# A change to a kernel

A Trainium2 kernel in Tile. Each change is traced through the code before it is run; then its result is given, and at the end why.

## The inputs

From the reference program:

~~~python
D_MODEL = 1024
BATCH = 1
SEQ = 512
DEPTH = 2
GRID_W = 64
CTX_LEN = 256
N_BRANCH = 4
BRANCH_W = D_MODEL // 2
HEAD_DIM = 64
A_HEADS = BRANCH_W // HEAD_DIM
A_KV = 2
W_HEADS = BRANCH_W // HEAD_DIM
W_KV = 2
WINDOW = 128
Q_BLOCK = 128
B_GROUPS = 4
B_GROUP_W = BRANCH_W // B_GROUPS
CHUNK = 128
M_HEADS = 4
M_HD = BRANCH_W // M_HEADS
M_CHUNK = 128
CONV_W = 3
ROPE_THETA = 10000.0
EPS = 1e-6
IN_LAYOUT = (
    ('a_q', A_HEADS * HEAD_DIM), ('a_k', A_KV * HEAD_DIM), ('a_v', A_KV * HEAD_DIM), ('a_gate', BRANCH_W),
    ('w_q', W_HEADS * HEAD_DIM), ('w_k', W_KV * HEAD_DIM), ('w_v', W_KV * HEAD_DIM), ('w_gate', BRANCH_W),
    ('g_u', BRANCH_W), ('g_v', BRANCH_W), ('g_gate', BRANCH_W),
    ('m_qkv', 3 * BRANCH_W), ('m_i', 2 * M_HEADS), ('m_f', 2 * M_HEADS), ('m_o', BRANCH_W), ('m_gate', BRANCH_W),
    ('merge', N_BRANCH * D_MODEL),
)
D_IN = sum(size for _, size in IN_LAYOUT)
kernel_name = 'hybrid_prefix_dit_block'
def setup_inputs(seed: int = 0) -> dict:
    key = jax.random.key(seed)
    ks = jax.random.split(key, 24)
    f32 = jnp.float32
    def nrm(k, shape, s):
        return jax.random.normal(k, shape, f32) * s
    return {
        'x': nrm(ks[0], (BATCH, SEQ, D_MODEL), 1.0),
        'c': nrm(ks[1], (BATCH, D_MODEL), 1.0),
        'ctx': nrm(ks[2], (BATCH, CTX_LEN, D_MODEL), 1.0),
        'c_ctx': nrm(ks[3], (D_MODEL,), 1.0),
        'w_mod': nrm(ks[4], (DEPTH, D_MODEL, 3 * D_MODEL), 0.2 * D_MODEL ** -0.5),
        'b_mod': nrm(ks[5], (DEPTH, 3 * D_MODEL), 0.02),
        'g_pre': 1.0 + nrm(ks[6], (DEPTH, D_MODEL), 0.02),
        'g_post': 1.0 + nrm(ks[7], (DEPTH, D_MODEL), 0.02),
        'w_in': nrm(ks[8], (DEPTH, D_MODEL, D_IN), D_MODEL ** -0.5),
        'a_q_norm': 1.0 + nrm(ks[9], (DEPTH, HEAD_DIM), 0.02),
        'a_k_norm': 1.0 + nrm(ks[10], (DEPTH, HEAD_DIM), 0.02),
        'w_sink': nrm(ks[11], (DEPTH, W_HEADS), 0.5),
        'sg_ln_g': 1.0 + nrm(ks[12], (DEPTH, BRANCH_W), 0.02),
        'sg_ln_b': nrm(ks[13], (DEPTH, BRANCH_W), 0.02),
        'sg_w': nrm(ks[14], (DEPTH, B_GROUPS, CHUNK, CHUNK), CHUNK ** -0.5),
        'sg_b': 1.0 + nrm(ks[15], (DEPTH, B_GROUPS, CHUNK), 0.1),
        'm_conv': nrm(ks[16], (DEPTH, CONV_W, 3 * BRANCH_W), CONV_W ** -0.5),
        'm_b_i': nrm(ks[17], (DEPTH, 2, M_HEADS), 0.1),
        'm_b_f': jnp.linspace(3.0, 6.0, M_HEADS, dtype=f32) + nrm(ks[18], (DEPTH, 2, M_HEADS), 0.1),
        'm_norm': 1.0 + nrm(ks[19], (DEPTH, BRANCH_W), 0.02),
        'w_branch': nrm(ks[20], (DEPTH, N_BRANCH, BRANCH_W, D_MODEL), BRANCH_W ** -0.5),
        'w_out': nrm(ks[21], (DEPTH, D_MODEL, D_MODEL), D_MODEL ** -0.5),
    }
def setup_inputs(seed=0):
    import zlib
    import numpy as np
    out = dict(_drawn_inputs(seed))
    spreads = {}
    factors = {'ctx': 4.364,
     'c_ctx': 4.592,
     'g_pre': 8.0,
     'g_post': 8.0,
     'a_q_norm': 8.0,
     'a_k_norm': 8.0,
     'w_sink': 8.0,
     'sg_ln_g': 8.0,
     'sg_ln_b': 8.0,
     'sg_b': 5.68,
     'm_b_i': 8.0,
     'm_norm': 8.0}
    for name, (base, spread) in spreads.items():
        noise = np.random.default_rng([zlib.crc32(name.encode()), seed]).standard_normal(out[name].shape)
        drawn = base * np.exp(spread * noise) if base else spread * noise
        out[name] = jnp.asarray(drawn.astype(out[name].dtype))
    for name, factor in factors.items():
        out[name] = (out[name] * factor).astype(out[name].dtype)
    return out
~~~

## The kernel

This version passes the check below. Parts that the changes do not touch are left out, as marked.

~~~python
from contextlib import ExitStack
import numpy as np
import concourse.bass as bass
import concourse.tile as tile
from concourse import mybir
from concourse._compat import with_exitstack
F32 = mybir.dt.float32
F32R = mybir.dt.float32r
AF = mybir.ActivationFunctionType
ALU = mybir.AluOpType
AX = mybir.AxisListType
PSUM = bass.MemoryType.PSUM
DRAM = bass.MemoryType.DRAM
D = 1024
KT = 8
XT = 4
NT = 6
NTOK = 768
SEQ = 512
EPS = 1e-6
NEG = -1.0e30
UW = 2176
def _in_units():
    r = lambda a, n: list(range(a, a + n))
    units = {}
    units["a_kv"] = r(512, 256) + r(5632, 16)
    units["a_q0"] = r(0, 256)
    units["a_q1"] = r(256, 256)
    units["w_kv"] = r(1792, 256)
    units["w_q0"] = r(1280, 256)
    units["w_q1"] = r(1536, 256)
    q, k, v = 4096, 4608, 5120
    order = []
    for h in range(4):
        order += [q + 128 * h, k + 128 * h, v + 128 * h]
    for i in range(6):
        units[f"m{i}"] = r(order[2 * i], 128) + r(order[2 * i + 1], 128)
    for i in range(2):
        units[f"m_o{i}"] = r(5648 + 256 * i, 256)
        units[f"g_v{i}"] = r(3072 + 256 * i, 256)
        units[f"g_u{i}"] = r(2560 + 256 * i, 256)
    for b, o in enumerate((768, 2048, 3584, 6160)):
        for i in range(2):
            units[f"gate{b}_{i}"] = r(o + 256 * i, 256)
    return units
IN_UNITS = _in_units()
UNIT_POS = {n: i for i, n in enumerate([n for n in IN_UNITS if n != "a_kv"])}
MERGE0 = 6672
OFF = 250
NEXT_AT = (0,1)
PP_FROM = 1
RATIO = ((1.5, 1.3, 1.5), (1.2, 0.4, 1.5))
LAGS = ((1,2),(2,2),(1,1))
LEAD = (4,6)
LAG = 26.0
SIDE_UNITS = ([(0, i) for i in range(8, 12)] + [(1, i) for i in range(8)], [(1, i) for i in range(8, 12)])
SIDE_FROM = (30, 10)
SIDE_RATE = (0.8, 0.6)
SIDE_K = 1
AFTER = {(0, 6): "g_v0", (0, 7): "g_v1", (2, 0): "g_u0", (2, 3): "g_u1"}
FILL_ORDER = (
    "w_kv w_q0 gate0_0 m0 m1 a_q1 m2 m3 m_o0 gate0_1 w_q1 t0_2 m4 gate1_0 t2_3 gate1_1 gate2_0 t3_3 t0_0 t2_0 gate2_1 t1_1 t1_0 gate3_0 m_o1 m5 t0_3 t1_3 t2_1 t0_1 t3_1 gate3_1 t1_2",
    "a_q1 m0 w_kv gate0_0 w_q0 m1 m2 g_v0 m3 w_q1 t1_1 m4 m_o0 gate0_1 t1_2 g_v1 t3_0 t0_2 m_o1 gate1_0 m5 t2_2 t0_3 g_u0 g_u1 gate1_1 t3_2 t2_0 gate2_0 gate2_1 t3_3 gate3_0 t3_1 gate3_1 t0_1 t1_3")
FIRST1 = (("x",1),("kv",4),("q",2),("kv",9),("w",1),("q",9))
FIRST0 = (("kv", 3), ("q", 3), ("kv", 9), ("w", 1), ("q", 9))
SPOTS = [{} if "g_v0" in f.split() else AFTER for f in FILL_ORDER]
GROUPS = (((4, 5, 0, 1), (2, 3)), ((0, 1), (2, 3)))
EARLY = [(l, int(n[1]), int(n[3])) for l in range(2) for n in FILL_ORDER[l].split() if n[0] == "t"]
WHOLE = [(l, b, j) for l in range(2) for b in range(4) for j in range(KT) if (l, b, j // 2) not in EARLY]
@with_exitstack
def tile_hybrid_block(ctx, tc, A, out):
    nc = tc.nc
    sy, act, dve, pool, pe = nc.sync, nc.scalar, nc.vector, nc.gpsimd, nc.tensor
    const = ctx.enter_context(tc.tile_pool(name="const", bufs=1))
    xtp = ctx.enter_context(tc.tile_pool(name="xt", bufs=1))
    wp = ctx.enter_context(tc.tile_pool(name="w", bufs=2))
    bigp = ctx.enter_context(tc.tile_pool(name="big", bufs=4))
    mp = ctx.enter_context(tc.tile_pool(name="m", bufs=8))
    vp = ctx.enter_context(tc.tile_pool(name="v", bufs=2))
    tp = ctx.enter_context(tc.tile_pool(name="t", bufs=2))
    yp = ctx.enter_context(tc.tile_pool(name="y", bufs=8))
    ps_s = ctx.enter_context(tc.tile_pool(name="ps_s", bufs=2, space=PSUM))
    ps_b = ctx.enter_context(tc.tile_pool(name="ps_b", bufs=1, space=PSUM))
    ps_d = ctx.enter_context(tc.tile_pool(name="ps_d", bufs=3, space=PSUM))
    dp = ctx.enter_context(tc.tile_pool(name="dram", bufs=1, space=DRAM))
    def S():
        return ps_s.tile([128, 1024], F32, tag="s", name="s")
    def B():
        return ps_b.tile([128, 512], F32, tag="b", name="b")
    def DB():
        return ps_d.tile([128, 512], F32, tag="d", name="d")
    def BIG(shape, dt=F32):
        return bigp.tile(shape, dt, tag="big", name="big")
    def M(n=768, dt=F32):
        return mp.tile([128, n], dt, tag="m", name="m")
    def V6(shape, dt=F32):
        return vp.tile(shape, dt, tag="v", name="v")
    def T1():
        return tp.tile([128, 256], F32, tag="t1", name="t1", bufs=7)
    def ST():
        return tp.tile([128, 512], F32, tag="st", name="st", bufs=3)
    def XS(p=128, n=256):
        return tp.tile([p, n], F32, tag="xs", name="xs", bufs=4)
    def YD(n):
        return yp.tile([128, n], F32, tag="yd", name="yd")
    def YX(n):
        return yp.tile([128, n], F32, tag="yx", name="yx", bufs=12)
    def G48(n=48):
        return yp.tile([128, n], F32, tag="g", name="g", bufs=3)
    def v3(ap, k):
        return ap.rearrange("p (k n) -> p k n", k=k)
    def bc(ap, shape):
        return ap.to_broadcast(shape)
    def rd(ap):
        return ap.bitcast(F32)
    def ctile(name, shape):
        return const.tile(shape, F32, tag=name, name=name)
    cT = const.tile([128, KT, 2], F32, tag="cT", name="cT")
    act.dma_start(out=cT, in_=A["c_both"])
    cth = const.tile([128, KT, 2], F32, tag="cth", name="cth")
# ... lines 121 to 123 left out
    dve.tensor_scalar(cH, cT, 0.5, None, op0=ALU.mult)
    id_raw = ST()[:, :128]
    act.dma_start(out=id_raw, in_=A["c_ident"])
    ident_r = const.tile([128, 128], F32R, tag="ident", name="ident")
    dve.tensor_copy(ident_r, id_raw)
    ident = rd(ident_r)
    sel = ctile("sel", [128, 2])
    cP = XS().rearrange("p (k n) -> p k n", k=KT)
    dve.memset(cP, 0.0)
    dve.tensor_copy(cP[:, :, 0:2], cH)
    for i in range(2):
        dve.reduce_sum(out=sel[:, i:i + 1], in_=ident[:, i:128:32], axis=AX.X)
    mask, tri = ctile("mask", [128, 2, 128]), ctile("tri", [128, 2, 128])
    cosT, sinT = ctile("cosT", [128, XT, 64]), ctile("sinT", [128, XT, 64])
    ones = const.tile([128, 128], F32, tag="ones", name="ones")
    dve.memset(ones, 1.0)
    mhalf = const.tile([128, 8], F32, tag="mhalf", name="mhalf")
    dve.memset(mhalf, -0.5)
    FIRST = ["a_kv", "a_q0"]
    FILL = [f.split() for f in FILL_ORDER]
    BRANCHES = (0, 1, 3, 2)
    stream = []
    for l in range(2):
        stream += [("in", l, n) for n in FIRST + FILL[l][:1]] + [None] * (len(FILL[l]) - 1)
        for bi, b in enumerate(BRANCHES):
            for j in range(KT):
                if (l, b, j // 2) not in EARLY:
                    stream.append(("br", l, b, j))
                elif j % 2 == 0:
                    stream.append(("bp", l, b, j // 2))
                if (bi, j) in SPOTS[l]:
                    stream.append(("in", l, SPOTS[l][bi, j]))
        stream += [("out", l, i) for _ in GROUPS[l] for i in range(4)]
    def src_of(d):
        if d[0] == "in":
            if d[2] == "a_kv":
                return A["w_akv"][d[1]], 2176
            if d[2][0] == "t":
                return A["w_mg"][EARLY.index((d[1], int(d[2][1]), int(d[2][3])))], 2048
            return A["w_in"][d[1], UNIT_POS[d[2]]], 2048
        if d[0] == "br":
            return A["w_br"][WHOLE.index(d[1:])], 1536
        if d[0] == "bp":
            return A["w_bp"][EARLY.index(d[1:])], 1024
        return A["w_out"][d[1], d[2]], 2048
    ready = {}
    state = {"next": 0}
    def start_load(i):
        src, n = src_of(stream[i])
        hn = n // 2
        def half(j):
            raw = wp.tile([128, UW // 2], F32, tag="wr", name="wr", bufs=3)
            ins = sy.dma_start(out=raw[:, :hn], in_=src[:, j * hn:(j + 1) * hn])
            if i == 1:
                last[:] = [ins.ins]
            return raw[:, :hn]
        raws = [half(j) for j in range(2)] if i < 2 else [None, None]
        def split(halves=(0, 1)):
            if 0 in halves:
                ready[i] = tuple(wp.tile([128, UW], F32R, tag=t, name=t) for t in ("wh", "wl"))
            wh, wl = ready[i]
            for j in halves:
                raw = raws[j] if i < 2 else half(j)
                sl = slice(j * hn, (j + 1) * hn)
                act.copy(wh[:, sl], raw)
                dve.tensor_sub(wl[:, sl], raw, rd(wh[:, sl]))
        return split
    def emit_load(i):
        start_load(i)()
    def take(d, ahead=1):
        i = state["next"]
        assert stream[i] == d, (stream[i], d)
        state["next"] = i + 1
        for j in range(i, i + 1 + ahead):
            if j < len(stream) and j not in ready and stream[j] is not None:
                emit_load(j)
        return ready[i]
    def mm(o, l, r, start, stop):
        pe.matmul(o, l, r, start=start, stop=stop)
    modc, sums = {}, {}
    gates = [dp.tile([2, D], F32, name=f"gates{l}") for l in range(2)]
    gate_g, gate_c = {}, {}
    def side(units):
        def load(l, i, half):
            raw = wp.tile([128, UW // 2], F32, tag="wr", name="wr", bufs=3)[:, :1024]
            sy.dma_start(out=raw, in_=A["w_mod"][l, i][:, half * 1024:half * 1024 + 1024])
            return v3(raw, 4)
        sums = None
        for l, i in units:
            ns = 2 if l == 0 or i < 8 else 1
            for half in range(2):
                raw = load(l, i, half)
                yield
                if half == 0:
                    if sums is not None:
                        yield from side_sums(*sums)
                    acc = [T1() for _ in range(ns)]
                    sums = (l, i, acc)
                for k in range(4):
                    kk = 4 * half + k
                    for s in range(ns):
                        if kk == 0:
                            dve.tensor_scalar(acc[s], raw[:, k, :], cH[:, kk, s:s + 1], None, op0=ALU.mult)
                        else:
                            dve.scalar_tensor_tensor(out=acc[s], in0=raw[:, k, :], scalar=cH[:, kk, s:s + 1],
                                                     in1=acc[s], op0=ALU.mult, op1=ALU.add)
                    if k % SIDE_K == SIDE_K - 1 and k < 3:
                        yield
        yield
        yield from side_sums(*sums)
    def side_sums(l, i, acc):
        ns = len(acc)
        pc = DB()
        for s in range(ns):
            for h in range(2):
                mm(pc[:, 2 * s + h:2 * s + h + 1], acc[s][:, h * 128:h * 128 + 128], ones[:, 0:1], True, True)
        if (l, i) in ((1, 0), (0, 8), (1, 8)):
            n = 16 if i == 0 else 8
            raw = const.tile([128, 2, n], F32, tag=f"sums{n}", name="sums", bufs=1)
            bcol = const.tile([128, n], F32, tag=f"bcol{n}", name="bcol", bufs=1)
            gcol = const.tile([128, 8], F32, tag="gcol", name="gcol", bufs=2)
            small(out=bcol, in_=A["b_col"][l][:, 0:16] if n == 16 else A["b_col"][l][:, 16:24])
            small(out=gcol, in_=A["g_pre"][l] if n == 16 else A["g_pcol"][l])
            sums[l, i // 8] = (raw, bcol, gcol)
        raw, bcol, gcol = sums[l, i // 8]
        c = 2 * i if i < 8 else 2 * i - 16
        act.copy(raw[:, :ns, c:c + 2], pc[:, :2 * ns].rearrange("p (s h) -> p s h", s=ns))
        if i == 7:
            dve.tensor_add(raw, raw, bc(bcol.rearrange("p (o n) -> p o n", o=1), [128, 2, 16]))
            mc = modc[l] = const.tile([128, KT, 4], F32, tag="modc", name="modc", bufs=2)
            rv = raw.rearrange("p s (j h) -> p j s h", h=2)
            dve.tensor_copy(mc[:, :, 2:4], rv[:, :, :, 0])
            dve.scalar_tensor_tensor(out=mc[:, :, 0:2], in0=rv[:, :, :, 1], scalar=1.0,
                                     in1=bc(gcol.rearrange("p (n o) -> p n o", o=1), [128, 8, 2]),
                                     op0=ALU.add, op1=ALU.mult)
        elif i == 11:
            raw = raw[:, :ns, :]
            if l == 1:
                yield
            for op, t in ((ALU.add, bcol), (ALU.mult, gcol)):
                dve.tensor_tensor(out=raw, in0=raw, in1=bc(t.rearrange("p (o n) -> p o n", o=1), [128, ns, 8]), op=op)
            if l == 1:
                yield
                yield
            pt = DB()
            pe.transpose(pt[:8 * ns, :128], raw.rearrange("p s n -> p (s n)"), ident)
            rows = T1()[:8 * ns, :128]
            act.copy(rows, pt[:8 * ns, :128])
            sy.dma_start(out=gates[l][:ns].rearrange("s (n c) -> (s n) c", n=8), in_=rows)
    def load_gates(l, i):
        if i % 2 == 0:
            g = gate_g[l, i // 2] = M(512)
            sy.dma_start(out=g, in_=bc(gates[l][0:1, i * 256:i * 256 + 512], [128, 512]))
        if l == 0:
            gate_c[i] = XS()
            sy.dma_start(out=gate_c[i], in_=bc(gates[l][1:2, i * 256:i * 256 + 256], [128, 256]))
    def rstd(r, ss, n, cnt, eps, post=1.0):
        dve.tensor_scalar(r, ss, 1.0 / cnt, eps, op0=ALU.mult, op1=ALU.add)
        pool.tensor_tensor(out=r, in0=r, in1=mhalf[:, :n], op=ALU.pow)
        if post != 1.0:
            dve.tensor_scalar(r, r, post, None, op0=ALU.mult)
        return r
    xT = {}
    def new_xT():
        xT["h"] = xtp.tile([128, KT, NTOK], F32R, tag="xh", name="xh")
        xT["l"] = xtp.tile([128, KT, NTOK], F32R, tag="xl", name="xl")
    def load_mod(i):
        src = A["w_mod"][0, i]
        parts = {2: ((wp, "wh", UW, 8),), 3: ((wp, "wl", UW, 8),), 4: ((vp, "v", 1536, 6), (mp, "m", 768, 2)),
                 5: ((vp, "v", 1536, 6), (mp, "m", 768, 2)),
                 6: ((mp, "m", 768, 3), (mp, "m", 768, 3), (mp, "m", 768, 2))}.get(i, ((bigp, "big", 3072, 8),))
        w = []
        for p, tag, size, n in parts:
            raw = p.tile([128, size], F32, tag=tag, name=tag)
            k = len(w)
            sy.dma_start(out=raw[:, :n * 256], in_=src[:, k * 256:(k + n) * 256])
            w += [raw[:, q * 256:q * 256 + 256] for q in range(n)]
        return w
    held, last = {}, []
    def small(out, in_):
        with tc.issue_after(last[0]):
            sy.dma_start(out=out, in_=in_)
    def prologue():
        bcol = const.tile([128, 16], F32, tag="bcol16", name="bcol", bufs=1)
        gp = const.tile([128, KT], F32, tag="gpre", name="gpre")
        b1 = const.tile([128, KT], F32, tag="b1", name="b1")
        mc = modc[0] = const.tile([128, KT, 4], F32, tag="modc", name="modc", bufs=2)
        for t, src in ((bcol, A["b_col"][0][:, 0:16]), (gp, A["g_pre"][0]), (cosT, A["c_cos"]), (sinT, A["c_sin"]),
                       (mask, A["c_mask"]), (tri, A["c_tri"])):
            pool.dma_start(out=t, in_=src)
        dve.tensor_scalar(b1, bcol[:, 1:16:2], 1.0, None, op0=ALU.add)
        new_xT()
        xx = []
        pm, rows = [], {}
        def sums_of(j):
            ps = pm[j % len(pm)]
            for k in range(KT):
                q = 32 * (k % 4)
                mm(ps[q:q + 32, :256], cP[:, k, :], wm[j][k], k < 4, k >= 4)
        def rows_of(j):
            rows[j] = T1()
            act.copy(rows[j], pm[j % len(pm)][:, :256])
        def column(j):
            ps = pm[j % len(pm)]
            for h in range(2):
                mm(ps[:, 256 + 2 * h:258 + 2 * h], rows[j][:, h * 128:h * 128 + 128], sel, True, True)
            dve.tensor_scalar(mc[:, j, 2:4], ps[:, 256:258], bcol[:, 2 * j:2 * j + 1], None, op0=ALU.add)
            dve.tensor_scalar(mc[:, j, 0:2], ps[:, 258:260], b1[:, j:j + 1], gp[:, j:j + 1],
                              op0=ALU.add, op1=ALU.mult)
        def xa(t):
            return xx[t // 3][:, t % 3, :]
        def squares(t):
            ss, r = YD(1), YD(1)
            act.activation(jk, xa(t), AF.Square, accum_out=ss)
            pool.tensor_scalar(r, ss, 1.0 / 1024.0, EPS, op0=ALU.mult, op1=ALU.add)
            pool.tensor_tensor(out=r, in0=r, in1=mhalf[:, :1], op=ALU.pow)
            return r
        def turned(t, r):
            dve.tensor_scalar(xa(t), xa(t), r[:, 0:1], None, op0=ALU.mult)
            ps = S()
            for j in range(KT):
                pe.transpose(ps[:, j * 128:(j + 1) * 128], xa(t)[:, j * 128:(j + 1) * 128], ident)
            return ps
        def back(t, ps):
            act.copy(xa(t)[:, 0:384], ps[:, 0:384])
            dve.tensor_copy(xa(t)[:, 384:1024], ps[:, 384:1024])
        def channels(j):
            tmp = M(768)
            js = slice(j * 128, j * 128 + 128)
            for c, o, n, v in ((0, 0, 3, xx[0][:, :, js]), (0, 3, 1, xx[1][:, 0:1, js]), (1, 4, 2, xx[1][:, 1:3, js])):
                act.activation(tmp[:, o * 128:(o + n) * 128].rearrange("p (t q) -> p t q", t=n), v, AF.Identity,
                               bias=mc[:, j, 2 + c:3 + c], scale=mc[:, j, c:c + 1])
            dve.tensor_copy(xT["h"][:, j, :], tmp)
            dve.tensor_sub(xT["l"][:, j, :], tmp, rd(xT["h"][:, j, :]))
        def warm(n):
            for _ in range(n):
                mm(pm[0][:, 272:512], ident, cP.rearrange("p k n -> p (k n)")[:, 16:256], True, True)
        with tc.manual_schedule(engines={mybir.EngineType.PE, mybir.EngineType.Activation, mybir.EngineType.DVE, mybir.EngineType.SP}):
            wm = [load_mod(0)]
            for i in range(2):
                xx.append(BIG([128, 3, D]))
                for t in range(3 * i, 3 * i + 3):
                    sy.dma_start(out=xa(t), in_=A["x"][t] if t < XT else A["ctx"][t - XT])
            split0 = start_load(0)
            wm += [load_mod(i) for i in range(1, 4)]
# ... lines 369 to 411 left out
        for ps, t in zip(acc, TILES):
            held[t] = ps
    TOK_US = 2.65
    def in_unit(l, name):
        n = 272 if name == "a_kv" else 256
        wh, wl = take(("in", l, name), 0 if name == "a_q0" else 1)
        return v3(wh[:, :8 * n], 8), v3(wl[:, :8 * n], 8)
    def tok_mm(w, n, t):
        ps = DB()
        for k in range(KT):
            tok_step(ps, w, n, t, k)
        return ps
    def tok_step(ps, w, n, t, k):
        wh, wl = w
        ts = slice(t * 128, t * 128 + 128)
        h, lo = xT["h"][:, k, ts], xT["l"][:, k, ts]
        mm(ps[:, :n], h, wh[:, k, :n], k == 0, False)
        mm(ps[:, :n], h, wl[:, k, :n], False, False)
        mm(ps[:, :n], lo, wh[:, k, :n], False, k == KT - 1)
    SEGX, SEGC = slice(0, SEQ), slice(SEQ, NTOK)
    def seg_mm(wh, wl, mh, ml, nk, seg):
        ps = DB()
        n = seg.stop - seg.start
        for k in range(nk):
            mm(ps[:, :n], wh(k), mh(k)[:, seg], k == 0, False)
            mm(ps[:, :n], wh(k), ml(k)[:, seg], False, False)
            mm(ps[:, :n], wl(k), mh(k)[:, seg], False, k == nk - 1)
        return ps[:, :n]
    def xh_k(k):
        return xT["h"][:, k, :]
    def xl_k(k):
        return xT["l"][:, k, :]
    def x_seg(w, c, seg):
        wh, wl = w
        cs = slice(c * 128, c * 128 + 128)
        return seg_mm(lambda k: wh[:, k, cs], lambda k: wl[:, k, cs], xh_k, xl_k, KT, seg)
    def seg_us(seg, passes=24):
        return passes * 0.217 * (seg.stop - seg.start) / 512.0
    def rope_tables(g):
        tab = M(512).rearrange("p (s t d) -> p s t d", s=2, t=XT)
        gv = bc(g.rearrange("p (o d) -> p o d", o=1), [128, XT, 64])
        dve.tensor_mul(tab[:, 0], cosT, gv)
        dve.tensor_mul(tab[:, 1], sinT, gv)
        return tab[:, 0], tab[:, 1]
    def evacuate(ps, nh, g):
        n = nh * 64
        e, a = T1()[:, :n], T1()[:, :n]
        act.copy(e, ps[:, :n])
        r = None
        if g is not None:
            act.activation(a, ps[:, :n], AF.Square)
            ss = YD(4)[:, :nh]
            dve.tensor_reduce(out=ss, in_=a.rearrange("p (h d) -> p h d", h=nh), op=ALU.add, axis=AX.X)
            r = rstd(YD(4)[:, :nh], ss, nh, 64.0, EPS)
        return e, a, r
# ... lines 467 to 486 left out
    def turn(st, dst, mark, done):
        pt = DB().bitcast(F32R)
        for h in range(4):
            pe.transpose(pt[:, h * 128:(h + 1) * 128], st[:, h * 128:(h + 1) * 128].bitcast(F32R), ident_r)
        act.copy(dst, v3(pt, 4))
        if mark is not None:
            done.add(mark)
    stage2, stage3 = [], []
    def drain(n2, n3):
        while len(stage3) > n3:
            turn(*stage3.pop(0))
        while len(stage2) > n2:
            f, rest = stage2.pop(0)
            stage3.append((f(),) + rest)
    def idle_drain():
        drain(max(0, len(stage2) - 1), max(0, len(stage3) - 1))
    TILES = (4, 5, 0, 1, 2, 3)
# ... lines 504 to 516 left out
    def kv_unit(l, name, g, kT, Vt, after=None):
# ... lines 518 to 546 left out
        wh, wl = take(("in", l, name))
# ... lines 548 to 557 left out
    def mo_unit(l, i, omd, nq):
        w = in_unit(l, f"m_o{i}")
        g = T1()
        sy.dma_start(out=g, in_=bc(A["m_norm"][l, :, i * 256:i * 256 + 256], [128, 256]))
        for t in range(nq):
            ps = tok_mm(w, 256, t)
            idle_drain()
            th = T1()
            act.activation(th, ps[:, :256], AF.Tanh, scale=0.5)
            dve.scalar_tensor_tensor(out=th, in0=th, scalar=1.0, in1=g, op0=ALU.add, op1=ALU.mult)
            sy.dma_start(out=omd[2 * i:2 * i + 2, :, t * 128:(t + 1) * 128].rearrange("h p d -> p h d"), in_=v3(th, 2))
            yield TOK_US
# ... lines 570 to 592 left out
    def gelu2(dst, ps, acc=None):
        e, sq = T1(), T1()
        act.copy(e, ps)
        act.activation(sq, ps, AF.Square, scale=float(np.sqrt(0.044715)))
        dve.scalar_tensor_tensor(out=sq, in0=sq, scalar=1.0, in1=e, op0=ALU.add, op1=ALU.mult)
        act.activation(sq, sq, AF.Tanh, scale=float(np.sqrt(2.0 / np.pi)))
        dve.scalar_tensor_tensor(out=dst, in0=sq, scalar=1.0, in1=e, op0=ALU.add, op1=ALU.mult, accum_out=acc)
    def spatial(l, ydram, nq, tails, res):
# ... lines 601 to 611 left out
        sy.dma_start(out=lng, in_=bc(A["sg_ln_g"][l], [128, 512]))
        sy.dma_start(out=lnb, in_=bc(A["sg_ln_b"][l], [128, 512]))
        sy.dma_start(out=v3(ra[:, 512:768], 2), in_=A["sg_w"][l][:, 0:2, :])
        sy.dma_start(out=v3(rb[:, 512:768], 2), in_=A["sg_w"][l][:, 2:4, :])
        sgb = const.tile([128, 4], F32, tag="sgb", name="sgb")
        small(out=sgb, in_=A["sg_b"][l])
        V = BIG([128, NT, 512])
        vsum = const.tile([128, NT, 2], F32, tag="vsum", name="vsum")
# ... lines 620 to 652 left out
    def turn_out(v, dst):
        pt = DB()
        for g in range(2):
            pe.transpose(pt[:, g * 128:(g + 1) * 128], v[:, g * 128:(g + 1) * 128], ident)
        ys = T1()
        act.mul(ys, pt[:, :256], 0.5)
        sy.dma_start(out=dst.rearrange("g p t -> p g t"), in_=v3(ys, 2))
    def spatial_norm(v, vs, lng, lnb):
        nmu = YD(1)
        dve.tensor_add(nmu, vs[:, 0:1], vs[:, 1:2])
        dve.tensor_scalar(nmu, nmu, -1.0 / 512.0, None, op0=ALU.mult)
        ss = YD(1)
        jk = ST()
        act.activation(jk, v, AF.Square, bias=nmu[:, 0:1], accum_out=ss)
        r = rstd(YD(1), ss, 1, 512.0, 4.0 * EPS)
        dve.scalar_tensor_tensor(out=v, in0=v, scalar=nmu[:, 0:1], in1=lng, op0=ALU.add, op1=ALU.mult)
        dve.scalar_tensor_tensor(out=v, in0=v, scalar=r[:, 0:1], in1=lnb, op0=ALU.mult, op1=ALU.add)
    def spatial_mix(v, sgw, sgb):
        ps = DB()
        for g in range(4):
            gs = slice(g * 128, (g + 1) * 128)
            mm(ps[:, gs], sgw[g], v[:, gs], True, True)
        for g in range(4):
            gs = slice(g * 128, (g + 1) * 128)
            act.activation(v[:, gs], ps[:, gs], AF.Identity, bias=sgb[:, g:g + 1])
    def attend_scores(qT, kv, kT, hl, pair, mode, sc, sink, sums):
        is_x = pair[0] < XT
        Ps = []
        for t in pair:
# ... lines 682 to 717 left out
            P = M(n)
# ... lines 719 to 725 left out
        return Ps
    def attend_values(Ps, Vt, kv, pair, mode, yT, hl):
        is_x = pair[0] < XT
        if not is_x:
# ... lines 730 to 768 left out
    def attention(l, mode, b, ydram, rsd, res):
# ... lines 770 to 773 left out
        if mode == "W":
            sk = const.tile([128, 16], F32, tag="sink", name="sink")
# ... lines 776 to 778 left out
        for kv in range(2):
# ... lines 780 to 801 left out
        sy.dma_start(out=rsd[b].rearrange("h (t q) -> (h t) q", q=128), in_=rows[:8 * nq, :])
    def finish_attend(pend, ydram, b, mode):
        Ps, Vt, kv, pair, yT, hl, hp = pend
        yield from attend_values(Ps, Vt, kv, pair, mode, yT, hl)
        if hl % 2 == 1:
            sy.dma_start(out=ydram[b, 2 * kv + hp][:, pair[0] * 128:pair[0] * 128 + 256], in_=yT)
    KAPPA = 0.25 * 128.0 ** -0.5
    ORDER = ([4, 5, 0, 1, 2, 3], [5, 4, 3, 2, 1, 0])
    def gate_setup(l):
        G = const.tile([128, 2, 2, NT, 4], F32, tag="gates", name="gates")
        bia = const.tile([128, 16], F32, tag="gbias", name="gbias")
        small(out=bia, in_=bc(A["m_b"][l], [128, 16]))
        def after(t, ps):
            dve.tensor_add(G[:, :, :, t, :].rearrange("p a d h -> p (a d) h"),
                           ps[:, 256:272].rearrange("p (a h) -> p a h", a=4),
                           bia.rearrange("p (a h) -> p a h", a=4))
        return G, after
    def gate_math(l, G):
# ... lines 820 to 828 left out
        ps = B()
# ... lines 830 to 832 left out
        bs = const.tile([128, 48], F32, tag="gb", name="gb")
        bl = const.tile([128, 48], F32, tag="gbl", name="gbl")
# ... lines 835 to 837 left out
        u = const.tile([128, 2, 32], F32, tag="gu", name="gu")
# ... lines 839 to 843 left out
        ca = const.tile([64, 128], F32, tag="gca", name="gca")
        cb = const.tile([64, 128], F32, tag="gcb", name="gcb")
# ... lines 846 to 864 left out
        uc = const.tile([128, 128], F32, tag="guc", name="guc")
# ... lines 866 to 868 left out
        MP = const.tile([128, 2, 32], F32, tag="gmp", name="gmp")
        ML = const.tile([128, 2, 24], F32, tag="gml", name="gml")
# ... lines 871 to 886 left out
        fl2 = const.tile([128, 48], F32, tag="gfl", name="gfl")
        act.activation(fl2, Mt, AF.Exp, scale=-1.0)
        dve.tensor_scalar(fl2, fl2, 2.0, None, op0=ALU.mult)
        wk = const.tile([128, 48], F32, tag="gwk", name="gwk")
# ... lines 891 to 894 left out
        aa = const.tile([128, 48], F32, tag="gaa", name="gaa")
# ... lines 896 to 903 left out
        nmd = dp.tile([2, 4, NT * 128], F32, name=f"nmd{l}")
# ... lines 905 to 908 left out
    def mlstm_prep(h, gm, zd, nq, res):
# ... lines 910 to 941 left out
        W, Q, KW = [], [], []
# ... lines 943 to 963 left out
    def mlstm_scan(l, h, gm, pre, omd, nq, ydram):
# ... lines 965 to 967 left out
        C = [None, None]
        for s in range(NT):
# ... lines 970 to 1007 left out
            C = Cn
# ... lines 1009 to 1023 left out
        sy.dma_start(out=ydram[3, h][:, :n], in_=H[:, :n])
        yield 0.7
    def dense(l, ydram, sgd, thd, zd, omd, res, units):
        nq = NT if l == 0 else XT
        segs = [SEGX, SEGC] if l == 0 else [SEGX]
        for name in units:
            if name in ("a_kv", "w_kv"):
# ... lines 1031 to 1037 left out
                if name == "a_kv":
                    gq = const.tile([128, 64], F32, tag="gq", name="gq")
                    gk = const.tile([128, 64], F32, tag="gk", name="gk")
# ... lines 1041 to 1068 left out
            elif name[0] == "m":
                i = int(name[1])
                if i == 0:
                    taps = const.tile([128, 12, 3], F32, tag="taps", name="taps")
# ... lines 1073 to 1075 left out
    CHAINS = (("w_kv", "w_q0", "w_q1"), ("m_o0", "m_o1"), ("g_v0", "g_v1", "g_u0", "g_u1"), ("m0", "m1", "m2", "m3", "m4", "m5"))
    def needs(name):
        return int(name[:2] == "w_" or name == "g_v0"), int(name in ("w_kv", "g_v0"))
    def pick(left, cur, res):
        since = res["clock"] - LAG
        held = [res[w] + sum(n for at, x, n in res["late"] if x == w and at > since) + c
                for w, c in zip(("big", "v6"), needs(cur))]
        able = [n for n in left if not any(n in c and any(m in left for m in c[:c.index(n)]) for c in CHAINS)]
        for n in able:
            if all(not b or h + b <= ROOM[w] for b, h, w in zip(needs(n), held, ("big", "v6"))):
                return n
        return able[0]
# ... lines 1088 to 1109 left out
    def mixers(l, ydram, rsd, zd, omd, res):
# ... lines 1111 to 1118 left out
        for h in range(5):
# ... lines 1120 to 1127 left out
            while cur is not None or nxt is not None:
                if cur is not None:
# ... lines 1130 to 1132 left out
                    else:
                        yield c
                if nxt is not None and (wait is None or fits(res, wait)):
                    wait = None
                    try:
# ... lines 1138 to 1142 left out
                    except StopIteration as e:
                        pre, nxt = e.value, None
                elif nxt is not None and cur is None:
                    yield wait
            if h > 0:
                release(res, "big", 1 + h % 2)
    ROOM = {"big": 4, "v6": 2}
    def fits(res, c):
        if c[0] == "need":
            return c[1] in res["done"]
        return res[c[1]] + c[2] <= ROOM[c[1]]
    def release(res, what, n):
        res[what] -= n
        res["late"].append((res["clock"], what, n))
    def grab(res, what):
        res[what] += 1
        assert res[what] <= ROOM[what]
    def interleave(X, Dn, res, ratio):
# ... lines 1161 to 1163 left out
        def dstep():
# ... lines 1165 to 1169 left out
            for r in Dn:
                if isinstance(r, tuple):
                    if not fits(res, r):
                        held = r
                        return None
                    continue
                return r
            live = False
            return None
        while True:
            with tc.high_priority(OFF):
                c = next(X, None)
            if c is None:
                break
            if isinstance(c, tuple):
                while not fits(res, c):
                    r = dstep()
                    assert r is not None or fits(res, c), (c, held)
                    credit -= r or 0.0
                credit = max(credit, -8.0)
                continue
            credit += c * ratio[res["phase"]]
            res["clock"] += c
            while credit > 0 and live:
                r = dstep()
                if r is None:
# ... lines 1196 to 1200 left out
    def merge(l, ydram, rsd, sgd, thd):
# ... lines 1202 to 1204 left out
        tails = []
        gating = spatial(l, ydram, NT if want_c else XT, tails, None)
        zb = []
        zs = {}
        done = False
        rss = {}
        def gate_pair():
            return BIG([128, 4, NTOK], F32R), BIG([128, 4, NTOK], F32R)
        def load_rs(rs, b, k):
            for i in range(2):
                sy.dma_start(out=rs[64 * i:64 * i + 64, :n], in_=bc(rsd[b, 2 * k + i:2 * k + i + 1, :], [64, n]))
        def gated(b, k, pair):
            gh, gl = pair
            if b == BRANCHES[0] and k % 2 == 0:
                wide = V6([128, 2, NTOK])
                for i in range(2):
                    rss[k + i] = wide[:, i, :]
                    load_rs(wide[:, i, :], b, k + i)
            yt, sg = M(768), M(768)
            sy.dma_start(out=yt[:, :n], in_=ydram[b, k][:, :n])
# ... lines 1225 to 1236 left out
        for bi, b in enumerate(BRANCHES):
# ... lines 1238 to 1243 left out
            for j in range(KT):
                if bi == 0 and not want_c and j in (0, 3, 6, 7):
                    if j < 6:
                        zt = V6([128, 3, SEQ])
                        zb += [zt[:, i, :] for i in range(3)]
                    else:
                        zb.append(M(768))
                elif bi == 0 and want_c and j in (0, 2, 4):
                    zt = V6([128, 2, NTOK]) if j < 4 else BIG([128, 4, NTOK])
                    zb += [zt[:, i, :] for i in range(2 if j < 4 else 4)]
                z = zb[j]
                th = M(768)
                if (l, b, j // 2) in EARLY:
                    if j % 2 == 0:
                        ph, pl = take(("bp", l, b, j // 2))
                    o = (j % 2) * 512
                    sy.dma_start(out=th[:, :n], in_=thd[b, j][:, :n])
                else:
                    ph, pl = take(("br", l, b, j))
                    o = 1024
                    mh, ml = v3(ph[:, :1024], 8), v3(pl[:, :1024], 8)
                    for seg in segs:
                        ps = seg_mm(lambda k: mh[:, k, :], lambda k: ml[:, k, :], xh_k, xl_k, KT, seg)
                        act.activation(th[:, seg], ps, AF.Tanh, scale=0.5)
                bh, bl = v3(ph[:, o:o + 512], 4), v3(pl[:, o:o + 512], 4)
                dst = z if bi == 0 else th
                if bi == 0 and j < LEAD[l]:
                    for seg in segs:
                        pp = seg_mm(lambda k: bh[:, k, :], lambda k: bl[:, k, :], lambda k: gh[:, k, :],
# ... lines 1273 to 1275 left out
                else:
                    ps = S()
                    for k in range(4):
                        for (wt, m, first, last) in ((bh, gh, k == 0, False), (bh, gl, False, False),
                                                     (bl, gh, False, k == 3)):
                            for seg in segs:
                                mm(ps[:, seg], wt[:, k, :], m[:, k, seg], first, last)
                    dve.scalar_tensor_tensor(out=dst[:, :n], in0=th[:, :n], scalar=1.0, in1=ps[:, :n],
                                             op0=ALU.add, op1=ALU.mult)
                if bi > 0:
                    dve.tensor_add(z[:, :n], z[:, :n], th[:, :n])
                if bi == 3 and not want_c:
                    if j in (0, 3):
                        pt = BIG([128, 6, SEQ], F32R)
# ... lines 1290 to 1293 left out
                    elif j == 7:
                        parts.append(V6([128, 3, SEQ], F32R)[:, 0, :])
                    zs[j] = split_z(z, parts, n)
                elif bi == 3 and j < 6:
                    if j == 0:
                        pt = BIG([128, 4, NTOK], F32R)
                        parts = [pt[:, i, :] for i in range(4)]
                    elif j in (2, 4):
                        pt = V6([128, 2, NTOK], F32R)
                        parts = [pt[:, i, :] for i in range(2)]
                    elif j > 1:
                        parts = [M(768, F32R), M(768, F32R)]
                    zs[j] = split_z(z, parts, n)
                if bi == 3 and j >= 4:
                    load_gates(l, j - 4)
                if not want_c and bi < 3 and j >= PP_FROM and j < PP_FROM + 4:
                    if nxt is None:
                        nxt = gate_pair()
                    gated(BRANCHES[bi + 1], j - PP_FROM, nxt)
                if (bi, j) in SPOTS[l]:
                    while next(gating) is not None:
                        pass
                    done = SPOTS[l][bi, j] == "g_u1"
                elif done and tails:
                    tails.pop(0)()
        if want_c:
            pt = BIG([128, 4, NTOK], F32R)
            parts = [pt[:, i, :] for i in range(4)]
            for j in (6, 7):
                zs[j] = split_z(zb[j], parts, n)
        return zs
    def split_z(z, parts, n):
        h, lo = parts.pop(0), parts.pop(0)
        act.copy(h[:, :n], z[:, :n])
        dve.tensor_sub(lo[:, :n], z[:, :n], rd(h[:, :n]))
        return h, lo
    def finish(l, zs, xdram):
        OB = (DB, DB, DB, B)
        sst = const.tile([128, NT, 4], F32, tag="sst", name="sst")
        if l == 0:
            new_xT()
        obs, place = [], {}
        for i, t in enumerate(t for grp in GROUPS[l] for t in grp):
            place[t] = divmod(i, 3)
        late = []
        for grp in GROUPS[l]:
            for u in range(4):
                wh, wl = take(("out", l, u))
                wh, wl = v3(wh[:, :2048], 8), v3(wl[:, :2048], 8)
                us = slice(u * 256, u * 256 + 256)
                for t in grp:
                    ps = OB[state.setdefault("ob", 0) % len(OB)]()
                    state["ob"] += 1
                    ts = slice(t * 128, t * 128 + 128)
                    for k in range(KT):
                        h, lo = zs[k]
                        mm(ps[:, :256], h[:, ts], wh[:, k, :], k == 0, False)
                        mm(ps[:, :256], h[:, ts], wl[:, k, :], False, False)
                        mm(ps[:, :256], lo[:, ts], wh[:, k, :], False, k == KT - 1)
                    if late and u in NEXT_AT:
                        late.pop(0)()
                    if place[t][0] == len(obs):
                        obs.append(BIG([128, 3, D]))
                    o = obs[place[t][0]][:, place[t][1], :]
                    g = gate_c[u] if t >= XT else gate_g[l, u // 2][:, (u % 2) * 256:(u % 2) * 256 + 256]
                    dve.tensor_mul(o[:, us], ps[:, :256], g)
                    jk = T1()
                    act.activation(jk, ps[:, :256], AF.Square, accum_out=sst[:, t, u:u + 1])
                    if u == 3:
                        xn = finish_tile(l, t, o, sst, xdram)
                        if l == 0 and t % 2 == 0:
                            first = xn
                        elif l == 0:
                            late.append(lambda t=t, xns=(first, xn): next_x(t - 1, xns))
        return late
    def finish_tile(l, t, o, sst, xdram):
        s1 = YD(1)
        dve.reduce_sum(out=s1, in_=sst[:, t, :], axis=AX.X)
        r = rstd(YD(1), s1, 1, 1024.0, 16.0 * EPS)
        if l == 0:
            src = A["x"][t] if t < XT else A["ctx"][t - XT]
        else:
            src = xdram[t]
        si = 0 if t < XT else 1
        for h in range(2):
            hs = slice(h * 512, h * 512 + 512)
            x = ST()
            sy.dma_start(out=x, in_=src[:, hs])
            dve.scalar_tensor_tensor(out=o[:, hs], in0=o[:, hs], scalar=r[:, 0:1], in1=x, op0=ALU.mult, op1=ALU.add)
            if l == 1:
                sy.dma_start(out=out[t][:, hs], in_=o[:, hs])
        if l == 1:
            return None
        if t < XT:
            sy.dma_start(out=xdram[t], in_=o)
        ss = YD(1)
        act.activation(S(), o, AF.Square, accum_out=ss)
        r = rstd(YD(1), ss, 1, 1024.0, EPS)
        if si:
            dve.tensor_scalar(o, o, r[:, 0:1], None, op0=ALU.mult)
            return o[:, 0:512], o[:, 512:1024]
        xn = M(512), M(512)
        for h in range(2):
            dve.tensor_scalar(xn[h], o[:, h * 512:(h + 1) * 512], r[:, 0:1], None, op0=ALU.mult)
        return xn
    def next_x(t, xns):
        si = 0 if t < XT else 1
        mc = modc[1]
        tsl = slice(t * 128, t * 128 + 256)
        for q in range(2):
            ps = S()
            for j in range(4):
                for i, xn in enumerate(xns):
                    pe.transpose(ps[:, j * 256 + i * 128:j * 256 + i * 128 + 128], xn[q][:, j * 128:j * 128 + 128], ident)
            for i, xn in enumerate(xns):
                tmp = xn[q]
                for j in range(2):
                    jj = 4 * q + 2 * i + j
                    act.activation(tmp[:, j * 256:j * 256 + 256], ps[:, (2 * i + j) * 256:(2 * i + j) * 256 + 256],
                                   AF.Identity, bias=mc[:, jj, 2 + si:3 + si], scale=mc[:, jj, si:si + 1])
                js = slice(4 * q + 2 * i, 4 * q + 2 * i + 2)
                hs = xT["h"][:, js, tsl]
                dve.tensor_copy(hs, v3(tmp, 2))
                dve.tensor_sub(xT["l"][:, js, tsl], v3(tmp, 2), rd(hs))
    xdram = dp.tile([XT, 128, D], F32, name="x1")
    prologue()
    for l in range(2):
        ydram = dp.tile([4, 4, 128, NTOK], F32, name=f"yd{l}")
        sgd = dp.tile([4, 4, 128, NTOK], F32, name=f"sg{l}")
        omd = dp.tile([4, 128, NTOK], F32, name=f"om{l}")
        zd = dp.tile([12, 128, NTOK], F32, name=f"z{l}")
        rsd = dp.tile([2, 8, NTOK if l == 0 else SEQ], F32, name=f"rs{l}")
        thd = dp.tile([4, KT, 128, NTOK], F32, name=f"th{l}")
        res = {"done": set(), "big": 0, "v6": 0, "clock": 0.0, "late": [], "phase": 0}
        ga, gb = (dense(l, ydram, sgd, thd, zd, omd, res, [n]) for n in FIRST)
        steps = FIRST0 if l == 0 else FIRST1
        state["start"] = l
        for g, n in steps:
            for _ in range(n):
                if g == "w":
                    emit_load(state["next"])
                elif g == "x":
                    drain(0, 1)
                    late.pop(0)()
                else:
                    g = {"kv": ga, "q": gb}.get(g, g)
                    while isinstance(next(g, None), tuple):
                        pass
        state["start"] = 2
        interleave(mixers(l, ydram, rsd, zd, omd, res), fill(l, ydram, sgd, thd, zd, omd, res), res, RATIO[l])
        late = finish(l, merge(l, ydram, rsd, sgd, thd), xdram)
_OUTS = [((4, 128, 1024), "float32")]
def _layout(I):
# ... lines 1447 to 1450 left out
    r["ctx"] = f("ctx").reshape(2, 128, D)
    both = np.stack([f("c").reshape(D), f("c_ctx").reshape(D)], axis=-1)
    r["c_both"] = c(both.reshape(KT, 128, 2).transpose(1, 0, 2))
    def tiles(w, k):
        return c(w.reshape(k, 128, w.shape[-1]).transpose(1, 0, 2)).reshape(128, -1)
    w_mod, b_mod = f("w_mod"), f("b_mod")
    order = []
    for j in range(8):
        order += list(range(128 * j, 128 * j + 128)) + list(range(1024 + 128 * j, 1024 + 128 * j + 128))
    order += list(range(2048, 3072))
    r["w_mod"] = np.stack([np.stack([tiles(w_mod[l][:, order[256 * i:256 * i + 256]], 8) for i in range(12)])
                           for l in range(2)])
# ... lines 1463 to 1471 left out
    row = lambda l, b, j: tiles(w_br[l, b][:, 128 * j:128 * j + 128], 4)
    two = lambda g, l, b, i: np.concatenate([g(l, b, 2 * i), g(l, b, 2 * i + 1)], axis=1)
    r["w_br"] = np.stack([np.concatenate([col(*d), row(*d)], axis=1) for d in WHOLE])
    r["w_mg"] = np.stack([two(col, *d) for d in EARLY])
    r["w_bp"] = np.stack([two(row, *d) for d in EARLY])
    w_out = f("w_out")
    r["w_out"] = np.stack([np.stack([tiles(w_out[l][:, 256 * i:256 * i + 256], 8) for i in range(4)])
                           for l in range(2)])
    r["a_q_norm"] = f("a_q_norm").reshape(2, 1, 64)
# ... lines 1481 to 1487 left out
    r["m_conv"] = c(f("m_conv").reshape(2, 3, 12, 128)[:, :, jorder].transpose(0, 3, 2, 1))
    r["m_b"] = np.concatenate([f("m_b_i").reshape(2, 1, 8), f("m_b_f").reshape(2, 1, 8)], axis=2)
    r["m_norm"] = f("m_norm").reshape(2, 1, 512)
    f32 = np.float32
# ... lines 1492 to 1505 left out
    inv = f32(10000.0) ** (-np.arange(16, dtype=f32) / f32(16))
    ang = np.concatenate([(tok // 64).astype(f32)[:, None] * inv, (tok % 64).astype(f32)[:, None] * inv], axis=1)
    cs, sn = np.cos(ang).astype(f32), np.sin(ang).astype(f32)
    r["c_cos"] = c(np.concatenate([cs, cs], 1).reshape(4, 128, 64).transpose(1, 0, 2))
    r["c_sin"] = c(np.concatenate([sn, -sn], 1).reshape(4, 128, 64).transpose(1, 0, 2))
    return r
def kernel(**inputs):
    import concourse.bacc as _bacc
    from concourse.bass_utils import run_bass_kernel_spmd as _run
    nc = _bacc.Bacc("TRN2", target_bir_lowering=False, num_devices=1)
    arrays, aps = {}, {}
    for name, a in _layout(inputs).items():
        a = np.ascontiguousarray(a)
        arrays[f"in_{name}_dram"] = a
        aps[name] = nc.dram_tensor(f"in_{name}_dram", a.shape, mybir.dt.from_np(a.dtype), kind="ExternalInput").ap()
    shape, dtype = _OUTS[0]
    out = nc.dram_tensor("out_0_dram", shape, mybir.dt.from_np(np.dtype(dtype)), kind="ExternalOutput").ap()
# ... lines 1523 to 1527 left out
~~~

## The check

Each version is built for the chip and then run in the instruction-level simulator with its race detector on. The run must end, and the outputs must be finite and agree with the reference within bounds. A version can fail by a data race, a semaphore race, a deadlock, NaN or inf, wrong values, a read of memory that it has not written, or a refusal by the build. The simulator fills memory that was never written with NaN and refuses most reads of bytes that still belong to an earlier tile. Tile gives a tile its slot at its first write; tiles of one tag take their slots in the order in which the code first writes them, while other ready work may be reordered; a deadlock over slots is found when the kernel is built.

## Change 1, to the kernel above

~~~diff
--- before.py
+++ after.py
@@ -61,7 +61,7 @@
 FILL_ORDER = (
     "w_kv w_q0 gate0_0 m0 m1 a_q1 m2 m3 m_o0 gate0_1 w_q1 t0_2 m4 gate1_0 t2_3 gate1_1 gate2_0 t3_3 t0_0 t2_0 gate2_1 t1_1 t1_0 gate3_0 m_o1 m5 t0_3 t1_3 t2_1 t0_1 t3_1 gate3_1 t1_2",
     "a_q1 m0 w_kv gate0_0 w_q0 m1 m2 g_v0 m3 w_q1 t1_1 m4 m_o0 gate0_1 t1_2 g_v1 t3_0 t0_2 m_o1 gate1_0 m5 t2_2 t0_3 g_u0 g_u1 gate1_1 t3_2 t2_0 gate2_0 gate2_1 t3_3 gate3_0 t3_1 gate3_1 t0_1 t1_3")
-FIRST1 = (("x",1),("kv",4),("q",2),("kv",9),("w",1),("q",9))
+FIRST1 = (("kv",4),("q",2),("x",1),("kv",9),("w",1),("q",9))
 FIRST0 = (("kv", 3), ("q", 3), ("kv", 9), ("w", 1), ("q", 9))
 SPOTS = [{} if "g_v0" in f.split() else AFTER for f in FILL_ORDER]
 GROUPS = (((4, 5, 0, 1), (2, 3)), ((0, 1), (2, 3)))
@@ -165,7 +165,8 @@
             return A["w_br"][WHOLE.index(d[1:])], 1536
         if d[0] == "bp":
             return A["w_bp"][EARLY.index(d[1:])], 1024
-        return A["w_out"][d[1], d[2]], 2048
+        c, kh = divmod(d[2], 2)
+        return [A["w_out"][d[1], 2 * c + j][:, kh * 1024:kh * 1024 + 1024] for j in range(2)], 2048
     ready = {}
     state = {"next": 0}
     def start_load(i):
@@ -173,7 +174,8 @@
         hn = n // 2
         def half(j):
             raw = wp.tile([128, UW // 2], F32, tag="wr", name="wr", bufs=3)
-            ins = sy.dma_start(out=raw[:, :hn], in_=src[:, j * hn:(j + 1) * hn])
+            part = src[j] if isinstance(src, list) else src[:, j * hn:(j + 1) * hn]
+            ins = sy.dma_start(out=raw[:, :hn], in_=part)
             if i == 1:
                 last[:] = [ins.ins]
             return raw[:, :hn]
@@ -1336,29 +1338,41 @@
         for i, t in enumerate(t for grp in GROUPS[l] for t in grp):
             place[t] = divmod(i, 3)
         late = []
+        def wide(ap):
+            return ap.rearrange("p (h n) -> p h n", h=2)
         for grp in GROUPS[l]:
             for u in range(4):
-                wh, wl = take(("out", l, u))
-                wh, wl = v3(wh[:, :2048], 8), v3(wl[:, :2048], 8)
-                us = slice(u * 256, u * 256 + 256)
+                c, kh = divmod(u, 2)
+                wh, wl = (w[:, :2048].rearrange("p (h k n) -> p k h n", h=2, k=4) for w in take(("out", l, u)))
+                us = slice(c * 512, c * 512 + 512)
+                if kh == 0:
+                    banks = {}
                 for t in grp:
-                    ps = OB[state.setdefault("ob", 0) % len(OB)]()
-                    state["ob"] += 1
+                    if kh == 0:
+                        banks[t] = OB[state.setdefault("ob", 0) % len(OB)]()
+                        state["ob"] += 1
+                    ps = banks[t]
                     ts = slice(t * 128, t * 128 + 128)
-                    for k in range(KT):
-                        h, lo = zs[k]
-                        mm(ps[:, :256], h[:, ts], wh[:, k, :], k == 0, False)
-                        mm(ps[:, :256], h[:, ts], wl[:, k, :], False, False)
-                        mm(ps[:, :256], lo[:, ts], wh[:, k, :], False, k == KT - 1)
-                    if late and u in NEXT_AT:
+                    for k in range(4):
+                        h, lo = zs[4 * kh + k]
+                        mm(wide(ps), h[:, ts], wh[:, k], u % 2 == 0 and k == 0, False)
+                        mm(wide(ps), h[:, ts], wl[:, k], False, False)
+                        mm(wide(ps), lo[:, ts], wh[:, k], False, u % 2 == 1 and k == 3)
+                    if len(late) > 1:
                         late.pop(0)()
+                    if kh == 0:
+                        continue
                     if place[t][0] == len(obs):
                         obs.append(BIG([128, 3, D]))
                     o = obs[place[t][0]][:, place[t][1], :]
-                    g = gate_c[u] if t >= XT else gate_g[l, u // 2][:, (u % 2) * 256:(u % 2) * 256 + 256]
-                    dve.tensor_mul(o[:, us], ps[:, :256], g)
-                    jk = T1()
-                    act.activation(jk, ps[:, :256], AF.Square, accum_out=sst[:, t, u:u + 1])
+                    if t < XT:
+                        dve.tensor_mul(o[:, us], ps, gate_g[l, c])
+                    else:
+                        for i in range(2):
+                            dve.tensor_mul(o[:, c * 512 + i * 256:c * 512 + i * 256 + 256],
+                                           ps[:, i * 256:i * 256 + 256], gate_c[2 * c + i])
+                    jk = ST()
+                    act.activation(jk, ps, AF.Square, accum_out=sst[:, t, c:c + 1])
                     if u == 3:
                         xn = finish_tile(l, t, o, sst, xdram)
                         if l == 0 and t % 2 == 0:
@@ -1368,7 +1382,7 @@
         return late
     def finish_tile(l, t, o, sst, xdram):
         s1 = YD(1)
-        dve.reduce_sum(out=s1, in_=sst[:, t, :], axis=AX.X)
+        dve.reduce_sum(out=s1, in_=sst[:, t, :2], axis=AX.X)
         r = rstd(YD(1), s1, 1, 1024.0, 16.0 * EPS)
         if l == 0:
             src = A["x"][t] if t < XT else A["ctx"][t - XT]
~~~

### Trace

1. Hunks in diff order.
 - `FIRST1`: the `("x",1)` entry moves behind `("kv",4),("q",2)`.
 - `src_of`: an "out" load becomes a list of two [128,1024] pieces of `w_out`, blocks `2c` and `2c+1`, K half `kh`.
 - `half(j)`: takes `src[j]` when the source is a list (tag "wr").
 - `finish`: the PSUM tile is 512 wide and is opened at `kh == 0` and closed at `kh == 1`. Banks come from `OB` (tag "d" with 3, tag "b" with 1).
 - `finish`: the `late` pop is now governed by `len(late) > 1` instead of `u in NEXT_AT`.
 - Evacuation: 512 wide, `jk` moves from T1 to `ST()`, and `sst[:, t, c]` is written.
 - `finish_tile`: sums `sst[:, t, :2]`.

2. Do the weights land where they are read? For u=0, c=0 and kh=0. The pieces are columns 0:1024 of blocks 0 and 1, which is k 0..3 of each 256-column block. For u=3, c=1 and kh=1: blocks 2 and 3, columns 1024:2048, which is k 4..7. With `hn` = 1024, piece j lands at `wh[:, j*1024:...]`. The view `"p (h k n) -> p k h n"` with h=2, k=4 and n=256 covers 2048, so `wh[:, k]` is [128,2,256]. `zs[4 * kh + k]` picks the same K tiles. All the bytes are written by `split`. This closes.

3. Is the accumulation sound? `wide(ps)` is [128,2,256], 512 fp32, exactly one 2 KiB bank. Start is set at u=0,k=0 and at u=2,k=0. No other start touches that bank before stop at u=1,k=3 or u=3,k=3. The Trainium skill's PSUM page says that `first_mm` clears the bits of the whole bank on the written quadrants; here each open group has its own bank, so no other sum is disturbed. The 512-column output meets the one-bank limit.

4. Can four open banks deadlock? Layer 0, group (4,5,0,1): at u=0, `ob` 0..3 gives DB, DB, DB, B, filling 3 + 1 slots. At u=1 each is closed and evacuated. At u=2, `ob` 4..7 repeats the pattern. Group (2,3) takes `ob` 8,9 (DB, DB), then 10,11 (DB, B). Layer 1 starts at 12, with two open at a time. `next_x` and `finish_tile` use `S()`, a different tag. No cycle arises here.

5. Are the sums complete? `sst[:, t, 0]` comes from u=1 and `sst[:, t, 1]` from u=3, and the reduction reads only `:2`. `gate_g[l, c]` is 512 wide, loaded by `load_gates` at even i. `gate_c[2 * c + i]` covers 0..3. `jk` of `ST()` is [128,512], matching the input. This also closes.

6. Now the `late` list in layer 0. An entry is appended at u=3 for odd t, after the pop test in the same trip. Group (4,5,0,1), u=0..2: the list is empty. At u=3, t=4: nothing. At t=5: append `next_x(4)`, length 1. At t=0: length 1, no pop. At t=1: length 1, no pop, then append `next_x(0)`, length 2.

7. Group (2,3). u=0, t=2: `len(late) > 1` holds, so `next_x(4)` is issued, length 1. u=0, t=3: length 1, no pop. u=1 and u=2: length 1 throughout, no pop. u=3, t=2: no pop. u=3, t=3: no pop, then append `next_x(2)`. `finish` returns `[next_x(0), next_x(2)]`, two entries.

8. Does the older arithmetic differ? With `if late and u in NEXT_AT`, group (2,3) at u=0 popped at t=2 and again at t=3. Only `next_x(2)` was returned, which matched the single `("x",1)`. The new condition leaves one more, while `FIRST1` still has a count of 1.

9. Who issues the second entry? The printed main loop does `late.pop(0)()` once, for `g == "x"`, and that issues `next_x(0)`. Then `late = finish(...)` of layer 1 replaces the list. `finish` has its own local `late`, and no printed line between them pops the outer one. The omitted lines of `fill` and `mixers` are not shown taking the list as an argument. On the printed lines `next_x(2)` is never issued.

10. What does that leave unwritten? `finish(0, ...)` calls `new_xT()`, new tiles of tags "xh" and "xl" with one buffer each. `next_x(4)` writes columns 512:768 and `next_x(0)` columns 0:256. Columns 256:512, tokens 2 and 3, would come only from `next_x(2)`. The slot held layer 0's xT in those bytes.

11. Are those columns read? `tok_step` reads `xT["h"][:, k, ts]` for t = 2 and 3, and `seg_mm` with `SEGX` reads columns 0:512 of layer 1. `mo_unit` loops `range(nq)` with nq = 4, so t=2 reads 256:384. The read is unavoidable on every schedule, and hits bytes of an earlier tile.

12. The `FIRST1` move adds a second exposure. If the four "kv" steps follow `TILES = (4, 5, 0, 1, 2, 3)`, the third and fourth steps read tokens 0 and 1 before `next_x(0)` is traced. The `kv_unit` body is left out, so the exact step mapping stays open. If so, it is the same kind of fault, met earlier.

13. Could slots of tag "m" deadlock first? Layer 0 holds four "m" tiles for zs[3] and zs[5] and two for `gate_g`, beside two per x tile from `finish_tile`. The tiles of t=2 and t=3 have no reader now and release after their scale. The zs and gate slots free after group (2,3)'s products and evacuations, which need no new "m" tile. Tiles of t=0 and t=1 take 4 of 8 until `next_x(0)`. No certain cycle follows from the printed lines, although the left-out unit bodies keep a small doubt.

14. Forecast: the weight layout, banks and accumulation hold. The lost `next_x(2)` is certain on every schedule, so a layer 1 projection should read columns of xT that still hold the earlier tile's data. The simulator is expected to refuse that read before any output is compared. A slot deadlock at build is a lesser possibility.

Verdict before the run: it reads memory that it has not written, or goes out of bounds (chance of passing: 3 in 100).

### Result

The version read memory that it had not written, or went out of bounds.

~~~text
RuntimeError: Attempt to read data for sbuf tensor xh_12511 (id: 1544) accessed memory that's potentially conflicting with
  - xh_128 (line 290, id: 22)
~~~

## Trying a fix

Steps 6 to 10 found it: `xh_12511` is layer 1's `xT["h"]`, and `xh_128` is the layer 0 tile in that slot. Step 12's exposure shares the cause. The repair must issue `next_x(4)` and `next_x(0)` inside `finish`, leaving only `next_x(2)` for `("x",1)`.

~~~diff
--- before.py
+++ after.py
@@ -1359,5 +1359,5 @@
                         mm(wide(ps), h[:, ts], wl[:, k], False, False)
                         mm(wide(ps), lo[:, ts], wh[:, k], False, u % 2 == 1 and k == 3)
-                    if len(late) > 1:
+                    if late:
                         late.pop(0)()
                     if kh == 0:
~~~

`next_x(4)` now goes out at u=3, t=0 and `next_x(0)` at u=0, t=2, so one entry remains. Four kv steps likely read tokens 4, 5, 0, 1 and two q steps tokens 0, 1, before `("x",1)` supplies 2 and 3. The risks are a left-out unit reading further ahead, and the four "m" tiles of tokens 2 and 3 being held through those steps; both look moderate. Chance of passing: 79 in 100.

The patched version passed the check.

The run confirms that the changed pop removes the refused read with the new `FIRST1` kept; the patched version was not run on a chip. The patch cures the fault and replaces only the change's pop condition; the rest of the change stays. The pass shows that no step ahead of `("x",1)` reads a column not yet written and that the "m" slots suffice in this order. It does not show which tokens each of the four "kv" and two "q" steps reads, since the unit bodies are left out. The cause's "must" is too strong for `next_x(0)`: by the printed lines, another `("x",1)` before `("kv",4)` could also issue it.

## Why change 1 failed

The rule comes from the check's text: most reads of bytes that still belong to an earlier tile are refused. Each deferred `next_x` therefore has to be issued before the first read of its columns. Before the change, `if late and u in NEXT_AT:` popped twice at u=0 of group (2,3), and `("x",1)` stood ahead of every layer 1 projection. With `if len(late) > 1:` only `next_x(4)` was popped, and the single `("x",1)` could issue `next_x(0)` but not `next_x(2)`.

A chip would be harmed as well: by the code, layer 1 projections would multiply layer 0's activations for tokens 256:512. That was not run.

The trace in hindsight. The forecast was right. Step 7 decided it with the pop count, and steps 8 to 11 followed it to the read. Step 12 rested on the left-out `kv_unit` body; its early read is likely the first one refused, but the message gives no columns. The patched version has neither fault: `finish` issues `next_x(0)`, and the single `("x",1)`, still behind the four "kv" and two "q" steps, issues `next_x(2)` in time. Step 9 leaned on left-out `fill` and `mixers` lines, though their printed calls pass no `late`. The pass bears out steps 2 to 5 in the simulator, since those hunks are unchanged. It also settles step 13's slot doubt for the patched order; the failing version was built and ran up to the read.

To carry over. When a change alters the condition that pops a list of deferred writers, count appends and pops over every trip and match the remainder to the consumer's fixed count. When the consumer is moved, check that each deferred write still precedes the first read of its columns.
